# A change to a kernel

A Trainium2 kernel in raw Bass. Each change is traced through the code before it is run; then its result is given, and at the end why.

## The inputs

From the reference program:

~~~python
D_MODEL = 1024
BATCH = 1
SEQ = 256
DEPTH = 1
POOL_GROUPS = 4
POOL_WINDOWS = (2, 4, 8, 16)
POOL_GROUP_W = 128
POOL_W = POOL_GROUPS * POOL_GROUP_W
POOL_OUT_GROUP_W = D_MODEL // POOL_GROUPS
ATTN_HEADS = 16
HEAD_DIM = 64
ATTN_W = ATTN_HEADS * HEAD_DIM
Q_BLOCK = 128
N_BRANCH = 2
IN_W = POOL_W + 3 * ATTN_W + ATTN_HEADS + N_BRANCH * D_MODEL
PEER_HEADS = 8
N_KEYS = 128
N_EXPERTS = N_KEYS * N_KEYS
PEER_HALF = 128
PEER_KEY_DIM = 2 * PEER_HALF
PEER_TOPK = 16
TOK_CHUNK = 128
N_MOD = 6
EPS = 1e-6
NEG_INF = -1e30
SB_HEADS = 8
DIL_GROUPS = ((128, 1), (512, 4), (2048, 16))
DIL_HEADS_PER_GROUP = 4
N_DIL_GROUPS = len(DIL_GROUPS)
DIL_HEADS = DIL_HEADS_PER_GROUP * N_DIL_GROUPS
SB_WIDTH = SB_HEADS * HEAD_DIM
DIL_WIDTH = DIL_HEADS * HEAD_DIM
DIL_OUT_WIDTH = DIL_HEADS_PER_GROUP * HEAD_DIM
IN_COLS = 3 * SB_WIDTH + 3 * DIL_WIDTH + 2 * D_MODEL
ROPE_THETA = 10000.0
PEER_NKEYS = 128
PEER_EXPERTS = PEER_NKEYS * PEER_NKEYS
PEER_QDIM = 256
def setup_inputs(seed=0):
    out = dict(first_inputs(seed))
    for name, value in second_inputs(seed + 1).items():
        if name != "x":
            out[name + "_2"] = value
    return out
def setup_inputs(seed=0):
    import zlib
    import numpy as np
    out = dict(_drawn_inputs(seed))
    spreads = {}
    factors = {'norm1_g': 4.337,
     'pool_scale': 5.406,
     'norm2_g': 3.634,
     'b_ada_2': 6.018,
     'g_mix_2': 8.0,
     'g_ffn_2': 6.372,
     'g_final_2': 2.834}
    for name, (base, spread) in spreads.items():
        noise = np.random.default_rng([zlib.crc32(name.encode()), seed]).standard_normal(out[name].shape)
        drawn = base * np.exp(spread * noise) if base else spread * noise
        out[name] = __import__('jax').numpy.asarray(drawn.astype(out[name].dtype))
    for name, factor in factors.items():
        out[name] = (out[name] * factor).astype(out[name].dtype)
    return out
~~~

## The kernel

This version passes the check below. Parts that the changes do not touch are left out, as marked.

~~~python
from contextlib import ExitStack
import concourse.bass as bass
from concourse import mybir
F32 = mybir.dt.float32
U32 = mybir.dt.uint32
F32R = mybir.dt.float32r
ALU = mybir.AluOpType
ACT = mybir.ActivationFunctionType
AX = mybir.AxisListType.X
S = 256
D = 1024
KT = 8
# ... lines 13 to 19 left out
JG = 84
# ... lines 21 to 32 left out
PAIR0 = [sum(PAIRS[:i]) for i in range(16)]
N_PAIR = sum(PAIRS)
K_ID, K_ONE, K_IOTA, N_KC = 0, 128, 256, 384
K_P1 = 384
K_TRIF, K_ZERO, K_CAUS, K_BAND, K_SEL, K_FORM, N_P1 = 0, 512, 640, 768, 2816, 2824, 2828
K_P2 = K_P1 + N_P1
K_SM01, K_SNEG, K_TRII, K_PERM, K_COS, K_SIN, K_DIL, N_P2 = 0, 128, 256, 384, 512, 768, 1024, 2176
N_CONST = K_P2 + N_P2
W_POOLIN, W_F, W_Q, W_K, W_VV, W_GATE, W_OUT, W_WQ, W_U, W_V = 0, 4, 5, 13, 21, 29, 45, 53, 69, 197
# ... lines 42 to 47 stand in the diff
    DOT_AT.setdefault(46 + 2 * _m if _m < EARLY else JG - 1 + (_m - EARLY) * (NK - JG + 1) // (GK - EARLY), []).append(_m)
SUM_AT = {}
for _m in range(GK, N_GATHER):
    SUM_AT.setdefault(4 + (_m - GK) * 119 // GK, []).append(_m)
GELU_AT = 2
SQRT_AT = 14
RAW = [j >= JG - 1 or j in (5, 12, 19, 26, 33, 40) or j in range(45, 69, 2) or j in (71, 74, 77, 80) for j in range(NK)]
RAW_TILE = [any(RAW[j] and n == w + j for w in (W_U, W2_U) for j in range(NK)) for n in range(N_TILES)]
SPLIT = [RAW_TILE[:n + 1].count(False) for n in range(N_TILES)]
MODS = [0, 4, 1, 5, 2, 6, 3, 7] + list(range(8, 24))
N_START = 8
N_ROWS = 12
# ... lines 60 to 72 stand in the diff
    for j in range(NK):
        at = []
        for k in range(KT):
            if j >= JG:
                ks += 1
            if ks * NQ // (KT * (NK - 1 - JG)) > slots and slots <= NQ:
                at.append(k)
                slots += 1
        out.append(at)
    return out
SLOTS = u_slots()
SLOT0 = [sum(len(a) for a in SLOTS[:j]) for j in range(NK + 1)]
def gated_before(j):
    return max(SLOT0[j + 1] - 1, 0)
CHOICE = [80, 55] * 16 + [110, 150] + [105] * 8 + [55, 120] + [125, 125, 60, 125, 150, 125, 90] + [125, 125, 60, 125, 150, 125]
CHOSEN = {len(CHOICE) * o + 43: o for o in range(2)}
# ... lines 89 to 95 stand in the diff
            count += 1
        turns.append(count)
    return turns
TURNS = choice_turns()
def choose_steps(j):
    return TURNS[j]
WIDE = [not RAW[j] for j in range(NK)]
N_STEP = len(CHOICE)
def turn_of(step):
    return next(j for j in range(NK) if sum(TURNS[:j + 1]) > step)
PAIRED = [[turn_of(N_STEP * a + 31), min(turn_of(N_STEP * a + 34), JG - 2)] for a in range(2)]
EQUALS = [[turn_of(N_STEP * a + 43), min(turn_of(N_STEP * a + N_STEP - 1) + 1, JG - 2)] for a in range(2)]
POOL_ADDS = [WIDE[j] and not any(w[0] <= j <= w[1] for w in PAIRED + EQUALS) for j in range(NK)]
def added(blk, j):
    by = [WIDE[i] and POOL_ADDS[i] == POOL_ADDS[j] for i in range(NK)]
    return blk * sum(by) + sum(by[:j + 1])
def parted(blk, j):
    return blk * sum(WIDE) + sum(WIDE[:j + 1])
# ... lines 114 to 129 left out
    for blk in range(2):
# ... lines 131 to 146 left out
def times_done(blk, j):
    per = [gated_before(i) > 0 for i in range(NK)]
    return blk * sum(per) + sum(per[:j + 1])
# ... lines 150 to 154 left out
PART0 = [sum(len(parts_of(i)) for i in range(s)) for s in range(5)]
class Own:
    def __init__(self, e, sem):
        self.e, self.sem, self.n = e, sem, 0
# ... lines 159 to 168 left out
def two_block_kernel(nc, smalls, consts, fg1, fg2, cr1, cr2, x, wm1, wr1, win1, wf, wpool, wout1, wq1, sk1, u1, ur1, v1,
                     wr2, win2, wsb, wdil, wout2, wq2, sk2, u2, ur2, v2, out):
    with ExitStack() as ctx:
        def sb(name, shape, dt=F32):
            return ctx.enter_context(nc.sbuf_tensor(name, shape, dt))
        def sem(name):
            return ctx.enter_context(nc.semaphore(name))
# ... lines 176 to 183 left out
        KC = sb("KC", [128, N_KC])
        MC = sb("MC", [128, 96])
        GS = sb("GS", [128, 32])
        ST = sb("ST", [128, 48])
# ... lines 188 to 193 left out
        PB = [ctx.enter_context(nc.psum_tensor(f"PB{i}", [128, 512], F32)) for i in range(8)]
        s_small, s_x, s_kc, s_band = sem("s_small"), sem("s_x"), sem("s_kc"), sem("s_band")
        s_c2, s_wb, s_wd, s_out = sem("s_c2"), sem("s_wb"), sem("s_wd"), sem("s_out")
        s_fg = [sem("s_fg1"), sem("s_fg2")]
        s_slot = [sem(f"s_slot{i}") for i in range(NSLOT)]
        s_hi, s_lo, s_used = sem("s_hi"), sem("s_lo"), sem("s_used")
        s_pn = sem("s_pn")
        s_mdv = sem("s_mdv")
        s_silu, s_cond, s_mpe, s_mev, s_mcol, s_mod = sem("s_silu"), sem("s_cond"), sem("s_mpe"), sem("s_mev"), sem("s_mcol"), sem("s_mod")
        s_first = [sem(f"s_first{i}") for i in range(N_START)]
        s_chunk = [sem("s_chunk0"), sem("s_chunk1"), sem("s_chunk2")]
# ... lines 205 to 211 stand in the diff
        s_tr, s_gs, s_hv, s_hh, s_hl = sem("s_tr"), sem("s_gs"), sem("s_hv"), sem("s_hh"), sem("s_hl")
        s_dg, s_bp, s_bc, s_up, s_xu = sem("s_dg"), sem("s_bp"), sem("s_bc"), sem("s_up"), sem("s_xu")
        s_zv, s_za, s_fl, s_fo, s_zp = sem("s_zv"), sem("s_za"), sem("s_fl"), sem("s_fo"), sem("s_zp")
        s_pool, s_ro, s_form, s_hfree = sem("s_pool"), sem("s_ro"), sem("s_form"), sem("s_hfree")
        s_sc, s_nm, s_ex, s_sd = sem("s_sc"), sem("s_nm"), sem("s_ex"), sem("s_sd")
        s_tp, s_pt, s_pv, s_sg, s_y, s_ob = sem("s_tp"), sem("s_pt"), sem("s_pv"), sem("s_sg"), sem("s_y"), sem("s_ob")
        s_ev, s_ea, s_z, s_l1, s_lg, s_z2, s_az, s_be = (
            sem("s_ev"), sem("s_ea"), sem("s_z"), sem("s_l1"), sem("s_lg"), sem("s_z2"), sem("s_az"), sem("s_be"))
        s_raw, s_rot, s_rope, s_ps, s_os = sem("s_raw"), sem("s_rot"), sem("s_rope"), sem("s_ps"), sem("s_os")
        s_vs, s_vd = sem("s_vs"), sem("s_vd")
        s_br, s_bt, s_mt = sem("s_br"), sem("s_bt"), sem("s_mt")
# ... lines 223 to 248 left out
        ident = KC[:, K_ID:K_ID + 128]
        ones = KC[:, K_ONE:K_ONE + 128]
# ... lines 251 to 259 left out
        CRX = ar(15360, D)
# ... lines 261 to 343 left out
        def row_chunk(g):
            if g < 24:
                return ROWS1[:, ROW_SLOT[g], :, :]
            if g >= 24 + N_EARLY + N_MID:
                return ar(0, 2, D)
            return ROWS2[:, NEXT_SLOT[g], :, :] if g < 24 + N_EARLY else ROWS3[:, ROW_SLOT[g], :, :]
        def nth(g):
            return g if g < N_START else g - N_ROWS
        def chunk_landed(g):
            if g < N_START:
                return s_first[g], 16
            if 20 <= g < 24:
                return s_first[g - 20], 32
            if g >= 24 + N_EARLY + N_MID:
                return s_last, 16 * (g - 23 - N_EARLY - N_MID)
# ... lines 359 to 365 stand in the diff
            return PB[b], o, MR0[:, g, :] if g < N_START else MR4[:, g - 20, :]
        def chunk_source(g):
            return wm1[nth(g)].rearrange("u p (k n) -> p u k n", k=4)
        def dense(m):
            return HX[:, m, :].rearrange("p (s n) -> p s n", s=2)[:, :, 0:T]
        def both_parts(b):
            return PB[b][:, 0:2 * T].rearrange("p (s n) -> p s n", s=2)
        def row_source(g):
            return wr1[g - N_START] if g < 24 else wr2[g - 24]
        def sync_program(e):
# ... lines 376 to 381 left out
            def first_chunks(g0):
                for g in range(g0, g0 + 4):
                    e.dma_start(chunk(g), chunk_source(g)).then_inc(chunk_landed(g)[0], 16)
            first_chunks(0)
            for f, (kind, i) in enumerate(PLAN):
# ... lines 387 to 403 left out
                if (kind, i) == ("w", W_VV):
                    e.wait_ge(s_zp, 5)
                    e.dma_start(CRX, cr2).then_inc(s_crx, 16)
# ... lines 407 to 419 left out
                    e.dma_start(C2, consts[:, K_P2:K_P2 + N_P2]).then_inc(s_c2, 16)
                if (kind, i) == ("w", W2_GATE + 4):
                    e.wait_ge(s_ps, 4)
                    e.dma_start(WB, wsb.rearrange("(k p) n -> p k n", p=128)).then_inc(s_wb, 16)
                    e.wait_ge(s_rope, 6)
                    e.dma_start(WD, wdil.rearrange("(k p) n -> p k n", p=128)).then_inc(s_wd, 16)
            for a in range(2):
                e.wait_ge(s_fin, a + 1)
                e.dma_start(out.rearrange("(a p) d -> a p d", p=128)[a], OUT[:, a, :]).then_inc(s_out, 16)
            e.wait_ge(s_out, 32)
        def tensor_program(e):
            def busy(b, n):
                for _ in range(n):
                    e.matmul(PB[b][:, 0:128], ident, ones, start=True, stop=True)
            def three(o, ah, al, bh, bl, start, stop):
                e.matmul(o, ah, bh, start=start, stop=False)
                e.matmul(o, ah, bl, start=False, stop=False)
                return e.matmul(o, al, bh, start=False, stop=stop)
            def half(b, j, n, h0=None):
                wh, wl = (t.rearrange("p (k n) -> p k n", k=KT) for t in (hi(n), lo(n)))
                tile_ready(e, n)
                for k in range(KT):
                    if h0 is not None and k % 2 == 0:
                        e.wait_ge(s_hl, h0 + k // 2 + 1)
                    r = three(PB[b][:, 256 * j:256 * j + 256], wh[:, k, :], wl[:, k, :], HH[:, k, :], HL[:, k, :],
                              k == 0, k == KT - 1)
                r.then_inc(s_used, 1)
            def rows_half(bs, u, n, h0=None, step=2):
                wh, wl = (t.rearrange("p (k n) -> p k n", k=4) for t in (hi(n), lo(n)))
                tile_ready(e, n)
                for a, b in enumerate(bs):
                    tok = slice(128 * a, 128 * a + 128)
                    for k in range(4):
                        kk = 4 * u + k
                        if h0 is not None and kk % step == 0:
                            e.wait_ge(s_hl, h0 + kk // step + 1)
                        r = three(PB[b][:, 0:256], HH[:, kk, tok], HL[:, kk, tok], wh[:, k, :], wl[:, k, :],
                                  kk == 0, kk == KT - 1)
# ... lines 458 to 460 left out
            def columns(g):
                m = MODS[g]
                rows = chunk_sums(g)[2]
# ... lines 464 to 466 left out
                for j in range(2):
                    r = e.matmul(PB[0][:, 2 * m + j:2 * m + j + 1], rows[:, 128 * j:128 * j + 128], ones[:, 0:1],
                                 start=True, stop=True)
                r.then_inc(s_mcol, 1)
            def mod_chunk(g):
                w = chunk(g)
                ps, o, _ = chunk_sums(g)
                e.wait_ge(*chunk_landed(g))
# ... lines 475 to 486 left out
            def transposed(i):
                for a in range(2):
                    e.wait_ge(s_xa if a else s_xn, i + 1)
                    for k in range(KT):
                        o = 256 * (k // 4) + 128 * a
                        r = e.transpose(PB[4 + k % 4][:, o:o + 128], XN[:, a, 128 * k:128 * k + 128], ident)
                    r.then_inc(s_tr, 1)
                if i in (2, 3):
                    busy(3, 8)
            def bcast(i0, banks):
                for h in range(2):
                    b = banks[h]
                    for k in range(4):
                        kk = 4 * h + k
                        e.wait_ge(s_dg, 8 * i0 + kk + 1)
                        r = e.matmul(PB[b][:, 128 * k:128 * k + 128], ones, (DIAG if i0 else DIAG0)[kk], start=True,
                                     stop=True)
                        r.then_inc(s_bp, 1)
            def pool_in(c, u):
                n = W_POOLIN + 2 * u + c
                wh, wl = (t.rearrange("p (k n) -> p k n", k=4) for t in (hi(n), lo(n)))
                tile_ready(e, n)
                for a in range(2):
# ... lines 510 to 515 stand in the diff
                                  wl[:, k, :], (a, kk) == (0, 0), (a, kk) == (1, KT - 1))
                r.then_inc(s_used, 1)
            mod_chunk(0)
            mod_chunk(1)
            e.wait_ge(s_kc, 16)
# ... lines 521 to 526 stand in the diff
            columns(3)
            mod_chunk(4)
            pool_in(0, 0)
            mod_chunk(5)
            columns(4)
            columns(5)
            mod_chunk(6)
            pool_in(1, 0)
# ... lines 535 to 607 left out
            def weights(p):
                for m in range(2):
# ... lines 610 to 615 left out
                    for n in range(3):
                        r = e.transpose(PB[3 + m][:, 128 * n:128 * n + 128], sS[:, h % 6, 128 * n:128 * n + 128], ident)
# ... lines 618 to 679 left out
            def rows_out(c, u):
# ... lines 681 to 683 left out
                for a, b in enumerate(bs):
                    tok = slice(128 * a, 128 * a + 128)
                    for k in range(4):
                        kk = 4 * u + k
                        e.wait_ge(s_hl, 4 + kk + 1)
                        r = three(PB[b][:, 0:256], HH[:, kk, tok], HL[:, kk, tok], wh[:, k, :], wl[:, k, :],
                                  kk == 0, kk == KT - 1)
# ... lines 691 to 695 left out
            for c, u in OUT_ORDER:
                if (c, u) == (2, 0):
                    e.wait_ge(s_ob, 8)
                    e.wait_ge(s_sg, 8)
                if (c, u) == (3, 0):
                    e.wait_ge(s_up, 1)
                rows_out(c, u)
            for g in range(20, 24):
# ... lines 704 to 714 stand in the diff
            busy(6, 3)
# ... lines 716 to 721 stand in the diff
                for k in range(KT):
                    if k:
                        e.matmul(PB[b][:, 0:256], wl[:, k, :], HH[:, k, :], start=False, stop=False)
                    r = e.matmul(PB[b][:, :], wh[:, k, :], HX[:, k, :], start=k == 0, stop=k == KT - 1)
                    if k == 0:
                        e.matmul(PB[b][:, 0:256], wl[:, k, :], HH[:, k, :], start=False, stop=False)
                r.then_inc(s_used, 1)
            def peer(blk, n_q, n_u, n_v, h0):
# ... lines 730 to 746 left out
                for c in range(8):
                    if c < 3:
                        half(1 + c, 0, n_q + 2 * c, h0 if c == 0 else None)
                        half(1 + c, 1, n_q + 2 * c + 1)
                        if c == 0:
                            for k in range(KT):
                                r = e.transpose(PB[4 + k // 4][0:SP, 128 * (k % 4):128 * (k % 4) + 128], HT[:, k, T:S],
                                                ident)
# ... lines 755 to 775 left out
                for j in range(NK):
# ... lines 777 to 797 left out
                    for k in range(KT):
                        due = k in SLOTS[j]
                        if due or k == KT - 1 or (j, k) in ((JG - 1, 3), (NK - 1, 3)):
# ... lines 801 to 815 left out
                        if (j, k) == (JG - 1, 3):
                            e.wait_ge(s_top, 8 * blk + 8)
                            e.wait_ge(s_gi, 2 * blk + 2)
                            for s in range(3):
                                for a in range(2):
                                    r = e.transpose(PB[4 + s][:, 128 * a:128 * a + 128], GI[:, s, a, :], ident)
# ... lines 822 to 832 left out
                busy(0, 3)
                e.wait_ge(s_gm, NQ * (blk + 1))
                busy(0, 3)
# ... lines 836 to 847 left out
                def back(h):
                    for a in range(2):
                        for q in range(4):
                            e.wait_ge(s_yt, 8 * blk + 4 * h + q + 1)
                            r = e.transpose(PB[2 * h + a][:, 128 * q:128 * q + 128],
                                            YT[:, 4 * h + q, 128 * a:128 * a + 128], ident)
# ... lines 854 to 874 left out
            for n in range(1, 5):
                e.wait_ge(s_tx, n)
                busy(7, 3)
                e.wait_ge(s_tg, n)
                busy(7, 3)
            e.wait_ge(s_sq, 17)
            busy(7, 2)
            e.wait_ge(s_ms, 4)
            busy(7, 1)
            e.wait_ge(s_rt, 4)
            busy(7, 1)
            e.wait_ge(s_inv, 3)
            busy(7, 3)
# ... lines 888 to 904 left out
            def rows_both(b, u, n):
                wh, wl = (t.rearrange("p (k n) -> p k n", k=4) for t in (hi(n), lo(n)))
                tile_ready(e, n)
                for a in range(2):
                    tok = slice(128 * a, 128 * a + 128)
                    for k in range(4):
                        kk = 4 * u + k
                        r = three(PB[b][:, 256 * a:256 * a + 256], HH[:, kk, tok], HL[:, kk, tok], wh[:, k, :], wl[:, k, :],
                                  (a, kk) == (0, 0), (a, kk) == (1, KT - 1))
# ... lines 914 to 944 left out
            for c in range(3):
# ... lines 946 to 954 left out
                if c == 0:
                    e.wait_ge(s_lg, 6)
                    for h in range(8):
                        e.matmul(z0(h), triI, Lm0[:, pos(h), :], start=False, stop=False, skip_group_check=True)
                        e.matmul(z0(h)[:, 128:256], ones, Lm1[:, pos(h), :], start=False, stop=True, skip_group_check=True)
# ... lines 960 to 1006 left out
            def dilated_weights(s, which):
                for i in which:
# ... lines 1009 to 1013 left out
                    for n in range(3):
                        o = 384 * part + 128 * n
                        r = e.transpose(PB[3 + t % 2][:, 128 * n:128 * n + 128], sD[:, 2 * (s % 2) + m, o:o + 128], ident)
                    r.then_inc(s_tp, 1)
            def dilated_values(s):
# ... lines 1019 to 1023 left out
                for t in range(n):
                    g, kk = t // (1 + a), t % (1 + a)
                    for m in range(2):
                        h = 4 * g + 2 * P + m
                        r = e.matmul(PB[5][64 * m:64 * m + 64, 128 * a:128 * a + 128], vdN[:, kk, 64 * h:64 * h + 64],
# ... lines 1029 to 1053 left out
            dilated_values(3)
            branch_s(1)
            branch_s(2)
            e.wait_ge(s_os, 6)
            e.wait_ge(s_wd, 16)
            for k in range(3):
                branch_d(k)
            e.wait_ge(s_sg, 16)
# ... lines 1062 to 1067 stand in the diff
                if c:
                    e.wait_ge(s_up, 8 + (1, 3, 5)[c - 1])
                for u in range(2):
                    rows_half(bs, u, W2_OUT + 2 * c + u, 20 if c == 0 else None, 1)
            busy(7, 3)
            for n in (15, 16):
                e.wait_ge(s_xu, n)
                busy(7, 2)
            e.wait_ge(s_sq, 25)
            busy(7, 1)
            e.wait_ge(s_rt, 5)
            busy(7, 1)
            e.wait_ge(s_inv, 4)
            busy(7, 3)
            transposed(3)
            peer(1, W2_WQ, W2_U, W2_V, 28)
        def scalar_program(e):
            own = Own(e, s_a)
            filled = 0
            def fill(k, n=NW):
                nonlocal filled
                while filled < min(k + n, N_TILES):
# ... lines 1090 to 1096 left out
                    e.activation(hi(t), raw(("w", t), words(t)), ACT.Copy).then_inc(s_hi, 1)
            def copy(dst, src, done):
                e.activation(dst, src, ACT.Copy).then_inc(done, 1)
            def square(src, a, c, w, second=False):
                o = 8 + 8 * second + 4 * a + c
                junk = ar(21760 if second else 19712, 2, D)[:, a, w * c:w * c + w]
                return e.activation(junk, src, ACT.Square, accum_out=ST[:, o:o + 1])
# ... lines 1104 to 1106 left out
            def sqrt_table():
                e.activation(ST[:, 47:48], ones[:, 0:1], ACT.Sqrt)
            def norm_part(i, kp, mo, sh, gs):
                k = 2 * kp + 1
                e.wait_ge(s_tr, 2 * i + 2)
                e.wait_ge(s_gs, i + 4 if i else kp + 1)
                n = own.mark(e.activation(HT[:, k, :], PB[4 + k % 4][:, 256 * (k // 4):256 * (k // 4) + 256], ACT.Identity,
                                          bias=MC[:, mo + sh + k:mo + sh + k + 1], scale=GS[:, gs + k:gs + k + 1]))
                own.done(n)
                e.wait_ge(s_hv, 4 * i + kp + 1)
                e.activation(HH[:, 2 * kp:2 * kp + 2, :], HT[:, 2 * kp:2 * kp + 2, :], ACT.Copy).then_inc(s_hh, 1)
            def norm_mod(i, mo, sh, gs):
                own_h = [0] * 4
                def turned(kp):
                    k = 2 * kp + 1
                    own_h[kp] = own.mark(e.activation(
                        HT[:, k, :], PB[4 + k % 4][:, 256 * (k // 4):256 * (k // 4) + 256], ACT.Identity,
                        bias=MC[:, mo + sh + k:mo + sh + k + 1], scale=GS[:, gs + k:gs + k + 1]))
                def high(kp):
                    own.done(own_h[kp])
                    e.wait_ge(s_hv, 4 * i + kp + 1)
# ... lines 1128 to 1141 stand in the diff
            def chunk_out(g):
                ps, o, rows = chunk_sums(g)
                e.wait_ge(s_mpe, nth(g if g < N_START else g | 1) + 1)
                if g == 20:
                    e.wait_ge(s_hl, 12)
                copy(rows, ps[:, o:o + 256], s_mev)
            def chunk_in(g):
                e.dma_start(chunk(g), chunk_source(g)).then_inc(chunk_landed(g)[0], 16)
            def rows_in(g, done=0):
                if done:
                    e.wait_ge(s_mr, done)
                e.dma_start(row_chunk(g), row_source(g)).then_inc(chunk_landed(g)[0], 16)
# ... lines 1154 to 1188 left out
            e.activation(uT[:, :, 256:512], pair(2), ACT.Copy).then_inc(s_za, 2)
# ... lines 1190 to 1200 left out
            for h in range(2):
                e.wait_ge(s_pool, h + 1)
                e.activation(poT[:, 2 * h:2 * h + 2, :], pair(3 + h), ACT.Copy).then_inc(s_ro, 1)
# ... lines 1204 to 1216 left out
            def y_high(p):
# ... lines 1218 to 1222 left out
                e.activation(HH[:, p, :], yT[:, p, :], ACT.Copy).then_inc(s_hh, 1)
            for i in range(10):
                n = W_VV + 2 * i
                fill(n)
                if i < 8:
                    for m in range(2):
# ... lines 1229 to 1231 left out
                        for a, (s0, w) in enumerate(((0, 128), (128, 256))):
                            r = e.activation(sS[:, si, s0:s0 + w], sS[:, si, s0:s0 + w], ACT.Exp,
                                             bias=SX[:, 2, si, a:a + 1], accum_out=SX[:, 1, si, a:a + 1])
# ... lines 1235 to 1268 left out
            chunk_in(22)
            chunk_in(23)
            def out_proj(n0, x0):
                for c in range(4):
                    fill(n0 + 2 * c)
                    fill(n0 + 2 * c + 1)
                    if c == 0:
                        sqrt_table()
# ... lines 1277 to 1295 stand in the diff
                        square(X[:, a, 256 * c:256 * c + 256], a, c, 256).then_inc(s_sq, 1)
            root(1)
            scaled(XN, X, 1, 31)
            for g in range(20, 24):
                chunk_out(g)
# ... lines 1301 to 1306 stand in the diff
                        fill(n_q + 2 * c)
                        fill(n_q + 2 * c + 1)
                    if c == 0:
                        for h in range(2):
                            e.wait_ge(s_hr, 2 * blk + h + 1)
                            copy(HROW[0:SP, 512 * h:512 * h + 512], PB[4 + h][0:SP, :], s_hc)
                    if c == 1:
                        e.wait_ge(s_used, n_q + 2 * c + 2)
                        copy(qP[:, 2 * c:2 * c + 2, :], pair(1 + c % 3), s_qa)
                    if c >= 3:
                        for t in (2 * c, 2 * c + 1):
# ... lines 1318 to 1325 stand in the diff
                    nonlocal q_next
                    q = q_next
                    q_next += 1
                    i = q % 2
                    e.wait_ge(s_git, 3 * blk + 2)
                    if q >= 2:
                        e.wait_ge(s_gp, NQ * blk + q - 1)
                    for t in range(4):
# ... lines 1334 to 1337 left out
                def stage(n):
                    if n >= 4:
                        e.wait_ge(s_used, n_v + n - 3)
                    e.activation(HH[:, n % 4, 0:T], PG[:, V_ORDER[n], :], ACT.Copy).then_inc(s_ah, 1)
# ... lines 1342 to 1347 left out
                for j in range(NK):
                    if j and WIDE[j - 1]:
                        e.wait_ge(s_used, n_u + j)
                        b = 1 + (7 + j) % 3
                        if POOL_ADDS[j - 1]:
                            e.activation(PG[:, j - 1:j + 3:3, :], PB[b][:, 0:2 * T].rearrange("p (s n) -> p s n", s=2),
                                         ACT.Copy).then_inc(s_part, 1)
# ... lines 1355 to 1357 left out
                    if 2 <= j < JG and WIDE[j - 2]:
                        summed(j - 2)
                    if 1 <= j < JG and RAW[j - 1]:
                        unsplit(j - 1)
                    if j == JG - 1 and WIDE[j - 1]:
# ... lines 1363 to 1370 left out
                    if j == JG - 1:
# ... lines 1372 to 1375 left out
                    if j < JG - 1:
# ... lines 1377 to 1385 left out
                    if j >= JG - 1:
# ... lines 1387 to 1399 left out
                for n in range(NK - NW):
                    stage(n + 2)
                    fill(n_v + n)
                    if blk == 0 and n == 12:
                        e.wait_ge(s_cr, 32)
                        e.activation(CR[1], CR[1], ACT.Silu).then_inc(s_silu, 1)
# ... lines 1406 to 1412 left out
                for c in range(KT):
                    e.wait_ge(s_fp, 8 * blk + c + 1)
                    e.wait_ge(s_mod, 10 if blk else 7)
                    e.activation(YT[:, c, :], PB[c][:, T:T + S], ACT.Copy, scale=gate[:, c:c + 1]).then_inc(s_yp, 1)
# ... lines 1417 to 1424 left out
            peer(0, W_WQ, W_U, W_V, ACT.Gelu, MC[:, 40:48])
# ... lines 1426 to 1448 left out
            for c in range(3):
# ... lines 1450 to 1453 left out
                e.activation(qdT[:, 2 * c:2 * c + 2, :], pair(6 + c % 2), ACT.Copy, scale=0.125).then_inc(s_raw, 1)
# ... lines 1455 to 1472 left out
            for c in range(3):
# ... lines 1474 to 1478 left out
                for i in range(max(3 * c - 3, 0), 3 * c):
# ... lines 1480 to 1482 left out
                    if i < 4:
                        n = own.mark(e.activation(dst[:, :, 128:256], bank_z(i)[:, :, 128:256], ACT.Copy))
# ... lines 1485 to 1496 left out
            for i in range(8):
                s, u = i // 2, 2 * i + 1
                fill(W2_GATE + 2 * i)
                if i % 2 == 0:
                    for m in range(2):
                        si, L = 2 * (s % 2) + m, 384 * (1 + half_rows(s))
                        e.wait_ge(s_nm, 16 + 2 * s + m + 1)
                        e.activation(sD[:, si, 0:L], sD[:, si, 0:L], ACT.Exp, bias=ST[:, 16 + 2 * si:17 + 2 * si],
                                     accum_out=ST[:, 24 + 2 * si:25 + 2 * si]).then_inc(s_ex, 1)
                else:
                    dilated_turned(s, range(2))
# ... lines 1508 to 1514 stand in the diff
            fill(W2_GATE + 16)
            e.wait_ge(s_used, W2_OUT)
            for k in range(KT):
                e.wait_ge(s_mt, k + 1)
                e.activation(HH[:, k:k + 1, :], mT[:, k:k + 1, :], ACT.Copy).then_inc(s_hh, 1)
            bcast(1, (0, 6))
            out_proj(W2_OUT, 8)
# ... lines 1522 to 1524 left out
            peer(1, W2_WQ, W2_U, W2_V, ACT.Gelu_apprx_tanh, MC[:, 88:96])
            for a in range(2):
                root(5 + a, a, a + 1)
        def vector_program(e):
# ... lines 1529 to 1542 left out
                return e.tensor_scalar(dst[:, a, :], src[:, a, :], ST[:, col:col + 1], None, ALU.mult)
            def add_bias(mo, b_col, c0, c1):
                e.tensor_tensor(MC[:, mo + c0:mo + c1], PB[0][:, c0:c1], SM[:, b_col + c0:b_col + c1], ALU.add).then_inc(s_mod, 1)
            def add_rows(c0, c1, b_col, n):
                e.tensor_tensor(MC[:, c0:c1], MC[:, c0:c1], SM[:, b_col:b_col + c1 - c0], ALU.add).then_inc(s_mod, n)
            def row_sum(g, j):
                w, c = row_chunk(g)[:, j, :], 2 * g + j
                if j == 0:
# ... lines 1551 to 1558 stand in the diff
                    r.then_inc(s_mr if g < 24 else s_mdv, 1)
            row_next = [0]
            def row_sums(n):
                for _ in range(n):
                    row_sum(N_START + row_next[0] // 2, row_next[0] % 2)
                    row_next[0] += 1
            def conditions(c_col):
                e.wait_ge(s_small, 16)
# ... lines 1567 to 1589 left out
            def norm_mod(i, mo, sh, g_col, gs, h0, mod):
                if i:
                    e.wait_ge(s_mod, mod)
                    e.scalar_tensor_tensor(out=GS[:, gs:gs + 8], in0=MC[:, mo + sh + 8:mo + sh + 16], scalar=1.0,
                                           in1=SM[:, g_col:g_col + 8], op0=ALU.add, op1=ALU.mult).then_inc(s_gs, 1)
                def turned(kp):
                    k = 2 * kp
                    o = 256 * (k // 4)
                    e.tensor_scalar(HT[:, k, :], PB[4 + k % 4][:, o:o + 256], GS[:, gs + k:gs + k + 1],
                                    MC[:, mo + sh + k:mo + sh + k + 1], ALU.mult, ALU.add).then_inc(s_hv, 1)
                def low(kp):
                    ks = slice(2 * kp, 2 * kp + 2)
                    e.wait_ge(s_hh, h0 + kp + 1)
                    e.tensor_tensor(HL[:, ks, :], HT[:, ks, :], HH[:, ks, :].bitcast(F32), ALU.subtract).then_inc(s_hl, 1)
                if i:
                    e.wait_ge(s_tr, 2 * i + 2)
                    e.wait_ge(s_gs, i + 4)
                    turned(0)
                    turned(1)
                    low(0)
                    turned(2)
                    low(1)
                    turned(3)
# ... lines 1613 to 1615 left out
                for kp in range(4):
                    k = 2 * kp
                    both = (slice(k, k + 2), slice(8 + k, 10 + k))
                    e.wait_ge(s_mcol, k + 2)
                    for cs in both:
                        r = e.tensor_tensor(MC[:, cs], PB[0][:, cs], SM[:, C_B1 + cs.start:C_B1 + cs.stop], ALU.add)
                    r.then_inc(s_mod, 1)
                    e.wait_ge(s_mod, kp + 1)
                    e.scalar_tensor_tensor(out=GS[:, k:k + 2], in0=MC[:, both[1]], scalar=1.0,
                                           in1=SM[:, g_col + k:g_col + k + 2], op0=ALU.add, op1=ALU.mult).then_inc(s_gs, 1)
                    e.wait_ge(s_tr, 2)
                    e.wait_ge(s_gs, kp + 1)
                    turned(kp)
                    low(kp)
                    if kp < 3:
                        fill(0, kp + 1)
            def bcast(i0, col):
                if i0:
                    e.wait_ge(s_bp, 8 * i0)
                for kk in range(8):
                    e.tensor_scalar((DIAG if i0 else DIAG0)[kk], ident, col[:, kk:kk + 1], None, ALU.mult).then_inc(s_dg, 1)
# ... lines 1637 to 1646 left out
            e.tensor_reduce(SEL[:, :], ident.rearrange("p (g t) -> p t g", t=SP), AX, ALU.add).then_inc(s_sel, 1)
# ... lines 1648 to 1713 left out
            for i in range(10):
# ... lines 1715 to 1749 left out
                if i == 8:
                    e.wait_ge(s_mod, 5)
                    bcast(0, MC[:, 16:24])
# ... lines 1753 to 1769 left out
            def update(c, bs, pn, used, x0, bc):
                cs = slice(256 * c, 256 * c + 256)
                for a, b in enumerate(bs):
# ... lines 1773 to 1777 left out
                    if x0 + 2 * c + a >= 2:
                        e.wait_ge(s_xu, x0 + 2 * c + a - 1)
                    e.tensor_tensor(UP[:, a, :], PB[b][:, 0:256], BC[:, cs], ALU.mult).then_inc(s_up, 1)
                    e.wait_ge(s_up, x0 + 2 * c + a + 1)
                    e.tensor_tensor(X[:, a, cs], X[:, a, cs], UP[:, a, :], ALU.add).then_inc(s_xu, 1)
# ... lines 1783 to 1899 left out
            def peer(blk, n_q, n_u, n_v, gate):
                for c in range(8):
                    if c < 3:
                        fill(n_q + 2 * c)
                        fill(n_q + 2 * c + 1)
                    if c in (0, 2):
                        e.wait_ge(s_used, n_q + 2 * c + 2)
                        copy(qP[:, 2 * c:2 * c + 2, :], pair(1 + c % 3), s_qv)
                    if c >= 3:
                        for t in (2 * c, 2 * c + 1):
                            fill(n_q + t)
# ... lines 1911 to 1918 stand in the diff
                    if q >= 2:
                        e.wait_ge(s_gp, NQ * blk + q - 1)
                    for t in range(4):
                        c = 4 * q + t
                        r = e.tensor_scalar(OH[:, i, 1, t, :], iota, GIT[:, 2, c:c + 1], GIT[:, 0, c:c + 1],
                                            ALU.is_equal, ALU.mult)
                    r.then_inc(s_ov, 1)
                def gated(q, n):
# ... lines 1927 to 1962 left out
                    r.then_inc(s_spent, 1)
                for j in range(NK):
                    if j and WIDE[j - 1] and not POOL_ADDS[j - 1]:
                        e.wait_ge(s_part, parted(blk, j - 1))
                        e.tensor_tensor(PG[:, j - 1, :], PB[1 + (7 + j) % 3][:, 0:T], PG[:, j - 1, :],
                                        ALU.add).then_inc(s_sum, 1)
                    if j >= JG - 1:
                        fill(n_u + j)
# ... lines 1971 to 1976 stand in the diff
                    if j == JG - 1:
                        for _ in steps:
                            pass
                        own.done(own.n)
                        chosen(blk)
                        e.wait_ge(s_git, 3 * blk + 3)
                        one_hots(0)
                    for n in range(len(SLOTS[j])):
# ... lines 1985 to 1996 left out
                        times(NK - 1)
                    for m in DOT_AT.get(j, ()):
                        gathered(m)
                e.wait_ge(s_used, n_v)
                e.wait_ge(s_act, NK * blk + NK)
                e.wait_ge(s_gm, NQ * (blk + 1))
                e.wait_ge(s_tm, times_done(blk, NK - 1))
                for n in range(NK - NW):
# ... lines 2005 to 2012 stand in the diff
                stage(NK - 1)
                fill(n_v + NK - NW)
                def moved(i):
                    a, cs = i % 2, slice(512 * (i // 2), 512 * (i // 2) + 512)
                    e.wait_ge(s_xt, 4 * blk + i + 1)
                    e.tensor_tensor(X[:, a, cs], PB[i][:, :], X[:, a, cs], ALU.add).then_inc(s_tx, 1)
                def gained(i):
# ... lines 2020 to 2039 left out
            peer(0, W_WQ, W_U, W_V, MC[:, 40:48])
# ... lines 2041 to 2062 left out
            late_next = [24 + N_EARLY]
            def late_sums():
                for j in range(2):
                    row_sum(late_next[0], j)
# ... lines 2067 to 2175 left out
                        si = 2 * (s % 2) + m
                        e.wait_ge(s_ex, 16 + 2 * s + m + 1)
                        soft_div(si, [sD[:, si, 0:384 * (1 + a)]])
                fill(W2_GATE + 2 * i + 1)
                late_sums()
                if i == 4:
                    e.wait_ge(s_pv, 10)
                    copy(oD[:, 0, :], PB[5][:, 0:256], s_os)
# ... lines 2184 to 2190 stand in the diff
            e.wait_ge(s_sg, 16)
            for k in range(KT):
                b = BRANCH[k]
                e.wait_ge(s_br, k + 1)
                e.tensor_tensor(mT[:, k, :], PB[b][:, 0:256], gsT[:, k, :], ALU.mult).then_inc(s_bt, 1)
                e.tensor_tensor(gdT[:, k, :], PB[b][:, 256:512], gdT[:, k, :], ALU.mult).then_inc(s_bt, 1)
                e.wait_ge(s_bt, 2 * k + 2)
                e.tensor_tensor(mT[:, k, :], mT[:, k, :], gdT[:, k, :], ALU.add).then_inc(s_mt, 1)
# ... lines 2199 to 2208 left out
            peer(1, W2_WQ, W2_U, W2_V, MC[:, 88:96])
# ... lines 2210 to 2213 left out
        def gpsimd_program(e):
            def peer(blk, ur, v):
# ... lines 2216 to 2230 left out
                def beside(o, j0, j1):
                    for j in range(j0, j1):
# ... lines 2233 to 2235 left out
                        if o:
                            gathers(N_BUF + sum(len(DOT_AT.get(i, ())) for i in range(j + 1)))
# ... lines 2238 to 2268 left out
                                r.then_inc(s_em, 1)
                    if o == 0:
                        e.wait_ge(s_pk, blk + 1)
                        for g in range(128 // SP):
                            e.dma_start(SPX[SP * g:SP * g + SP, :, :], PK[128 - SP:128, g, :, :]).then_inc(s_sx, 16)
                        e.wait_ge(s_sx, 16 * (128 // SP) * (blk + 1))
                        gathers(N_BUF)
                gathers(N_GATHER)
# ... lines 2277 to 2310 stand in the diff
        with nc.Block() as block:
            block.sync(sync_program)
            block.tensor(tensor_program)
            block.scalar(scalar_program)
            block.vector(vector_program)
            block.gpsimd(gpsimd_program)
def constants():
    import numpy as np
# ... lines 2319 to 2361 left out
def kernel(**inputs):
# ... lines 2363 to 2376 left out
    def rows(w):
# ... lines 2378 to 2386 left out
    arrays = {
# ... lines 2388 to 2391 left out
        "wm1": halves(i["w_mod"][0])[[0, 4, 1, 5, 2, 6, 3, 7, 20, 21, 22, 23]], "wr1": rows(i["w_mod"][0][:, 2048:5120]),
# ... lines 2393 to 2398 left out
        "wr2": rows(i["w_ada_2"][0]),
# ... lines 2400 to 2415 left out
~~~

## The check

Each version is built for the chip and then run in the instruction-level simulator with its race detector on. The run must end, and the outputs must be finite and agree with the reference within bounds. A version can fail by a data race, a semaphore race, a deadlock, NaN or inf, wrong values, a read of memory that it has not written, or a refusal by the build. The simulator fills memory that was never written with NaN and refuses most reads of bytes that still belong to an earlier tile.

## Change 1, to the kernel above

~~~diff
--- before.py
+++ after.py
@@ -42,6 +42,10 @@
 W2_Q, W2_K, W2_QD, W2_VS, W2_KD, W2_VD, W2_GATE, W2_OUT, W2_WQ, W2_U, W2_V = (
     325, 329, 333, 339, 343, 349, 355, 371, 379, 395, 523)
 N_TILES = 651
+N_EARLY = 8
+N_MID = 8
+NEXT_SLOT = {24: 1, 25: 2, 26: 0, 27: 3, 28: 0, 29: 1, 30: 2, 31: 3}
+ROW_AT = {1 + 3 * i: (28 + i // 2, i % 2) for i in range(8)}
 EARLY = 12
 DOT_AT = {}
 for _m in range(GK):
@@ -60,13 +64,6 @@
 ROW_SLOT = {N_START + i: i % 3 if i < 11 else 0 for i in range(N_ROWS)}
 ROW_SLOT.update({24 + i: i % 2 for i in range(24)})
 ROW_LAND = {g: sum(ROW_SLOT[h] == s for h in ROW_SLOT if h <= g) for g, s in ROW_SLOT.items()}
-N_EARLY = 8
-N_MID = 8
-N_PROD = 4
-NEXT_SLOT = {24: 1, 25: 2, 26: 1, 27: 2, 28: 0, 29: 3, 30: 1, 31: 2}
-NEXT_LAND = {g: sum(NEXT_SLOT[h] == NEXT_SLOT[g] for h in NEXT_SLOT if h <= g) for g in NEXT_SLOT}
-def summed_before(g):
-    return g - 24 - N_PROD
 OUT_ORDER = [(0, 0), (1, 0), (0, 1), (1, 1), (2, 0), (2, 1), (3, 0), (3, 1)]
 def u_slots():
     out, ks, slots = [], 0, 0
@@ -89,7 +86,8 @@
 def choice_turns():
     work, turns, n, total = CHOICE * 2, [], 0, 0
     for j in range(NK):
-        share, count = sum(work) * min(j + 1, JG - 2) / (JG - 2), 0
+        rows = 130 * sum(i <= j for i in ROW_AT)
+        share, count = (sum(work) + 130 * len(ROW_AT)) * min(j + 1, JG - 2) / (JG - 2) - rows, 0
         while n < len(work) and total + work[n] <= share + 1e-6:
             total += work[n]
             n += 1
@@ -205,7 +203,6 @@
         s_late, s_last = [sem("s_late0"), sem("s_late1")], sem("s_last")
         s_cr, s_mr = sem("s_cr"), sem("s_mr")
         s_crx, s_next = sem("s_crx"), [sem(f"s_next{i}") for i in range(4)]
-        s_prod, s_msum = sem("s_prod"), sem("s_msum")
         s_sq, s_ms, s_rt, s_xn = sem("s_sq"), sem("s_ms"), sem("s_rt"), sem("s_xn")
         s_xa = sem("s_xa")
         s_inv = sem("s_inv")
@@ -359,7 +356,7 @@
             if g >= 24 + N_EARLY:
                 return s_late[ROW_SLOT[g]], 16 * ((g - 24 - N_EARLY) // 2 + 1)
             if g >= 24:
-                return s_next[NEXT_SLOT[g]], 16 * NEXT_LAND[g]
+                return s_next[NEXT_SLOT[g]], 16 * (1 + g // 28)
             return s_chunk[ROW_SLOT[g]], 16 * ROW_LAND[g]
         def chunk_sums(g):
             b, o = (1 + g % 3, 0) if g < 4 else (3, 0) if g < N_START else (2 + (g - 20) // 2, 256 * (g % 2))
@@ -510,6 +507,8 @@
                     tok = slice(128 * a, 128 * a + 128)
                     for k in range(4):
                         kk = 4 * u + k
+                        if (c, a) == (0, 0) and kk in (2, 4):
+                            busy(2 if kk == 2 else 3, 4)
                         if kk % 2 == 0:
                             e.wait_ge(s_hl, kk // 2 + 1)
                         r = three(PB[1 + c][:, 256 * a:256 * a + 256], HH[:, kk, tok], HL[:, kk, tok], wh[:, k, :],
@@ -521,6 +520,7 @@
             columns(0)
             columns(1)
             transposed(0)
+            busy(3, 10)
             mod_chunk(2)
             mod_chunk(3)
             columns(2)
@@ -704,11 +704,12 @@
                 mod_chunk(g)
             e.wait_ge(s_xu, 6)
             busy(6, 3)
-            for n in (7, 8):
-                e.wait_ge(s_xu, n)
-                busy(6, 2)
+            e.wait_ge(s_xu, 7)
+            busy(6, 3)
+            e.wait_ge(s_xu, 8)
+            busy(6, 4)
             e.wait_ge(s_sq, 9)
-            busy(6, 1)
+            busy(6, 2)
             e.wait_ge(s_rt, 2)
             busy(6, 1)
             e.wait_ge(s_inv, 2)
@@ -716,6 +717,7 @@
             transposed(1)
             for g in range(20, 24):
                 columns(g)
+            busy(3, 3)
             def whole(b, n):
                 wh, wl = (t.rearrange("p (k n) -> p k n", k=KT) for t in (hi(n), lo(n)))
                 tile_ready(e, n)
@@ -1062,6 +1064,9 @@
             for k in range(3, KT):
                 branch_s(k)
                 branch_d(k)
+            for n in (14, 15):
+                e.wait_ge(s_bt, n)
+                busy(1, 3)
             e.wait_ge(s_bt, 16)
             bcast(1, (0, 6))
             for c, bs in enumerate([(1, 2), (3, 1), (2, 3), (1, 2)]):
@@ -1128,14 +1133,9 @@
                     e.activation(HH[:, 2 * kp:2 * kp + 2, :], HT[:, 2 * kp:2 * kp + 2, :], ACT.Copy).then_inc(s_hh, 1)
                 e.wait_ge(s_tr, 2 * i + 2)
                 e.wait_ge(s_gs, i + 4)
-                turned(0)
-                turned(1)
-                high(0)
-                turned(2)
-                high(1)
-                turned(3)
-                high(2)
-                high(3)
+                for kp in range(4):
+                    turned(kp)
+                    high(kp)
             def scaled(dst, src, i, col):
                 e.wait_ge(s_inv, i + 1)
                 e.activation(dst[:, 1, :], src[:, 1, :], ACT.Copy, scale=ST[:, col:col + 1]).then_inc(s_xa, 1)
@@ -1277,19 +1277,9 @@
                     for a in range(2):
                         e.wait_ge(s_xu, x0 + 2 * c + a + 1)
                         square(X[:, a, 256 * c:256 * c + 256], a, c, 256).then_inc(s_sq, 1)
-            e.wait_ge(s_crx, 16)
-            e.activation(CRX, CRX, ACT.Silu).then_inc(s_silu, 1)
             sqrt_table()
-            def product_sum(g):
-                e.wait_ge(s_prod, g - 23)
-                for j in range(2):
-                    w, c = row_chunk(g)[:, j, :], 2 * g + j
-                    r = e.activation(w, w, ACT.Copy, accum_out=MC[:, c:c + 1])
-                r.then_inc(s_msum, 1)
             for i, (c, u) in enumerate(OUT_ORDER):
                 fill(W_OUT + i + 1, NW if i < 7 else 2)
-                if i in (5, 6):
-                    product_sum(19 + i)
                 if u:
                     for a in range(2):
                         e.wait_ge(s_xu, 2 * c + a + 1)
@@ -1301,6 +1291,8 @@
             norm_mod(1, 0, 24, 8)
             fill(W_WQ)
             fill(W_WQ + 1)
+            e.wait_ge(s_crx, 16)
+            e.activation(CRX, CRX, ACT.Silu).then_inc(s_silu, 1)
             def peer(blk, n_q, n_u, n_v, gelu, gate):
                 for c in range(8):
                     if c < 3:
@@ -1318,8 +1310,6 @@
                             fill(n_q + t)
                             e.wait_ge(s_used, n_q + t + 1)
                             copy(qP[:, t, :], PB[1 + t % 3][:, 256:512], s_qc)
-                            if blk == 0 and t in (6, 8):
-                                product_sum(23 + t // 2)
                 step = 0
                 q_next = 0
                 def one_hots():
@@ -1508,7 +1498,7 @@
                 fill(W2_GATE + u)
                 if i % 2:
                     e.wait_ge(s_used, W2_GATE + u + 1)
-                    e.wait_ge(s_mdv, summed_before(24 + N_EARLY + N_MID))
+                    e.wait_ge(s_mdv, N_EARLY + N_MID)
                     for p, dst in ((i - 1, gsT), (i, gdT)):
                         e.activation(dst[:, i - 1:i + 1, :], pair(6 + p % 2), ACT.Sigmoid).then_inc(s_sg, 1)
                     dilated_turned(s, range(2, len(parts_of(s))))
@@ -1551,8 +1541,8 @@
                     e.wait_ge(*chunk_landed(g))
                 if (g, j) == (N_START, 0):
                     e.wait_ge(s_cr, 16)
-                if (g, j) in ((24 + N_PROD, 0), (24 + N_EARLY, 0)):
-                    e.wait_ge(s_silu, 1 if g < 24 + N_EARLY else 2)
+                if (g, j) in ((24, 0), (24 + N_EARLY, 0)):
+                    e.wait_ge(s_silu, 1 if g == 24 else 2)
                 by = CRX if 24 <= g < 24 + N_EARLY else CR[g // 24]
                 r = e.tensor_tensor_reduce(w, w, by, 1.0, 0.0, ALU.mult, ALU.add, MC[:, c:c + 1])
                 if j:
@@ -1911,8 +1901,8 @@
                             e.wait_ge(s_qc, 10 * blk + t - 5)
                             e.tensor_tensor(qP[:, t, :], PB[1 + t % 3][:, 0:256], qP[:, t, :], ALU.add).then_inc(s_qv, 1)
                             if blk == 0 and t in (7, 9, 11, 13):
-                                row_sum(28 + (t - 7) // 2, 0)
-                                row_sum(28 + (t - 7) // 2, 1)
+                                row_sum(24 + (t - 7) // 2, 0)
+                                row_sum(24 + (t - 7) // 2, 1)
                 steps = choose(blk)
                 def one_hots(q):
                     i = q % 2
@@ -1971,6 +1961,8 @@
                     if blk == 0 and j == 16:
                         e.wait_ge(s_mcol, nth(24))
                         add_bias(0, C_B1, 40, 48)
+                    if blk == 0 and j in ROW_AT:
+                        row_sum(*ROW_AT[j])
                     for _ in range(choose_steps(j)):
                         next(steps, None)
                     fill(n_u + j)
@@ -2005,8 +1997,7 @@
                     stage(n + 2)
                     fill(n_v + n)
                     if blk == 0 and n == 12:
-                        e.wait_ge(s_mdv, N_EARLY - N_PROD)
-                        e.wait_ge(s_msum, N_PROD)
+                        e.wait_ge(s_mdv, N_EARLY)
                         add_rows(48, 48 + 2 * N_EARLY, C_B2, 2)
                     for m in SUM_AT.get(n, ()):
                         gathered(m)
@@ -2184,7 +2175,7 @@
             e.wait_ge(s_pv, 12)
             copy(oD[:, 1, :], PB[5][:, 0:256], s_os)
             fill(W2_GATE + 16)
-            e.wait_ge(s_mdv, summed_before(48))
+            e.wait_ge(s_mdv, 24)
             add_rows(48 + 2 * N_EARLY, 96, C_B2 + 2 * N_EARLY, 1)
             e.wait_ge(s_mod, 10)
             bcast(1, MC[:, 64:72])
@@ -2277,34 +2268,20 @@
             e.wait_ge(s_y, 8)
             def load(g):
                 e.dma_start(row_chunk(g), row_source(g)).then_inc(chunk_landed(g)[0], 16)
-            def products(g):
-                e.wait_ge(*chunk_landed(g))
-                for j in range(2):
-                    w = row_chunk(g)[:, j, :]
-                    r = e.tensor_tensor(w, w, CRX, ALU.mult)
-                r.then_inc(s_prod, 1)
             load(24)
             load(25)
-            e.wait_ge(s_silu, 1)
-            products(24)
-            products(25)
-            for g in (26, 27):
-                e.wait_ge(s_msum, g - 25)
-                load(g)
-            products(26)
-            products(27)
             e.wait_ge(s_mcol, nth(24))
-            load(28)
-            load(29)
-            for g in (30, 31):
-                e.wait_ge(s_msum, g - 27)
+            load(26)
+            load(27)
+            for g, done in ((29, 1), (30, 2), (28, 3), (31, 4)):
+                e.wait_ge(s_mdv, done)
                 load(g)
             peer(0, ur1, v1)
             for g in range(24 + N_EARLY, 48):
                 if g < 24 + N_EARLY + N_MID:
-                    e.wait_ge(s_mdv, summed_before(max(24 + N_EARLY, g - 1)))
+                    e.wait_ge(s_mdv, max(N_EARLY, g - 25))
                 else:
-                    e.wait_ge(s_mdv, summed_before(g))
+                    e.wait_ge(s_mdv, g - 24)
                     e.wait_ge(s_ps, 4)
                 e.dma_start(row_chunk(g), row_source(g)).then_inc(chunk_landed(g)[0], 16)
             peer(1, ur2, v2)
~~~

### Trace

1. Hunks in order.
 - `N_EARLY`/`N_MID` move up. New `NEXT_SLOT`, `ROW_AT`. `N_PROD`, `NEXT_LAND`, `summed_before` removed.
 - `choice_turns` charges 130 per row sum.
 - `s_prod`, `s_msum` removed. `chunk_landed` for g 24..31 becomes `16 * (1 + g // 28)`.
 - `busy` added or enlarged: banks 2/3 in `pool_in`, 3 after `transposed(0)`, 6 after the out projection, 3 after the columns, 1 after the branches.
 - Scalar `norm_mod` order. `product_sum` removed. Silu of `CRX` later.
 - Vector: silu wait, row sums 24..27 at t=7..13, 28..31 at `ROW_AT` turns. `s_mdv` thresholds change.
 - GpSimd: `products` removed, load order new.

2. Slots. g=24,25,26,27 go to 1,2,0,3; 28,29,30,31 go to 0,1,2,3. Each slot is used twice. `1 + g // 28` is 1 for 24..27 and 2 for 28..31, so the targets are 16 and 32. The counts match the DMAs.

3. Are slots overwritten before being summed? The GpSimd loop is `for g, done in ((29, 1), (30, 2), (28, 3), (31, 4))`. Slot 1 needs 24 summed, which is `s_mdv` 1; slot 2 needs 25, value 2; slot 0 needs 26, value 3; slot 3 needs 27, value 4. All four match the vector's order 24,25,26,27 at t=7,9,11,13. The second DMA on each `s_next` is issued only after the first was consumed, so no wait is met by a mixture of increments.

4. Can these waits form a cycle? `load(26)` waits for `s_mcol` 12 (`nth(24)` = 12). Eight plus four columns give 12, and `columns(20..23)` precedes the tensor `peer`. Vector t=7 waits `s_silu` 1, which scalar issues after `norm_mod(1, ...)` and before its `peer`. `s_crx` comes from sync at W_VV. GpSimd now enters `peer` only after the t=13 sum. The t≤13 work printed uses `s_used`, `s_qc` and `s_qv`, and its row sums use `s_silu` and `s_next`, whose loads GpSimd issues before its peer; nothing printed there waits for GpSimd's peer. No cycle is visible.

5. Row sums in turns. `ROW_AT` = 1:(28,0), 4:(28,1), 7:(29,0), ..., 16:(30,1), 19:(31,0), 22:(31,1). Order ascends, and `if j == 0` takes the landing wait before each pair. `s_mdv` reaches 8 after turn 22. `(g, j) in ((24, 0), (24 + N_EARLY, 0))` waits 1 at 24 and 2 at 32; the second Silu is at n==12. `add_rows(48, 64)` waits `s_mdv` 8, and columns 2g+j = 48..63 are all written by the vector now. At j=16 `add_bias` touches 40..47 only.

6. Later thresholds. g=32,33: `max(8, g-25)` = 8. g=34: 9, meaning 32 is summed, which is its slot-0 predecessor. g=39: 14. g=40: 16, g=47: 23. The scalar wait of 16 and the vector wait of 24 equal 8+8 and 24 chunks. The old values were four lower throughout because four chunks bypassed `s_mdv`. The printed uses are consistent.

7. `choice_turns`. CHOICE sums to 2160+260+840+175+800+710 = 4945; twice is 9890, plus 1040 is 10930, or 133.29 per turn. j=0: share 133.29 fits 80 only. j=1: 266.6-130 = 136.6 fits 80+55. Growth stays positive (3.3 on row turns). At j=81 the share is 10930-1040 = 9890, so every step is issued by JG-2. Half 0 ends at (4945+1040)/133.29 = 44.9, turn 44, before the first dot at 46. Step 43 falls at turn 33, so EQUALS[0] = [33, 45]. PAIRED[0] = [24, 26]. POOL_ADDS, `added` and `parted` are derived from the same tables, so counts follow. The hidden `beside` bounds are not shown.

8. Does `busy` in `pool_in` damage a bank? u=0, kk=2: bank 2. It held chunk 1, whose rows `columns(1)` used; `pool_in(1, 0)` starts bank 2 later. u=1, kk=4: bank 3, used by chunks 2 and 4..7. Could chunk 7 still be uncopied, with the order after `pool_in(1, 0)` hidden? `pool_in(0, 1)` waits `s_hl` 4 at kk=6, which needs `s_mcol` 8, so `columns(7)` must be issued earlier on the tensor queue or the passing kernel would hang. Its source rows come from the bank-3 copy. The open group of c=1 sits in bank 2, so clearing bits in bank 3 harms nothing.

9. Other `busy`. Bank 3 after `transposed(0)`: its first user is `mod_chunk(2)`, later. Bank 6 was already used at those places, and `transposed(1)` rewrites it with start afterwards. Bank 3 after `columns(23)`: chunks 22 and 23 were copied for those columns, provided the hidden lines 464-466 hold the `s_mev` wait; `half` on bank 3 follows.

10. Bank 1 at `s_bt` 14 and 15. Vector increments 2k+1 and 2k+2, so at 14 banks of k≤6 are free, while k=7 may still be read until 16. A collision needs `BRANCH[7]` == 1. `BRANCH` is in left-out lines, so this stays open; the skill page on PSUM makes it an error if so, since a TensorE write and a VectorE read of one bank and quadrant collide.

11. Scalar `norm_mod`: turned(0), high(0) needs `s_hv` 1; high(1) needs 2. Vector does turned 0 and 1, then low(0) on `s_hh` 1, turned(2), low(1) on `s_hh` 2, turned(3). Scalar high(2) needs `s_hv` 3, available after low(0); high(3) needs 4, available after low(1). It runs through. Scalar reads banks 5 and 7, vector 4 and 6.

12. `CRX` and ROWS2 now live until turn 22 rather than t=13. Does anything overwrite them? `CRX` is arena 15360..16383; the square junk starts at 19712. The raw-to-Silu delay lies inside its old lifetime. Late loads to `ar(0, 2, D)` come after `s_mdv` 16. Gathers follow `s_pk`; if that comes from the choice half that reaches step 43 at turn 33, they are past turn 22. Whether `PG` or the choice buffers overlap ROWS2 is in left-out lines. Operands of the moved `tensor_tensor_reduce` are the same SBUF forms as before.

13. Weighing: slots, counts and queue orders all close. The riskiest new accesses are the row sums of 28..31 during the U turns, ordered by `s_next` 32 and by `e.wait_ge(s_mdv, done)`, with aliasing unseen; next is `busy(1, 3)` before `s_bt` 16. Neither shows a fault in the printed lines, so a pass is forecast; were it to fail, a data race would be the likeliest form.

Verdict before the run: it passes the check (chance of passing: 77 in 100).

### Result

The version passed the check. It also gave the right result on a Trainium2 chip.

## Why change 1 passed

A near version failed with a data race:

~~~text
PsumBankConflict: PSUM bank conflict (core 0): DVE READ(PB0) and the earlier PE WRITE(PB0) both use PSUM bank 0, partitions 0-31, and nothing orders them: the earlier instruction is PE instruction #37 and engine DVE is only synchronized with PE instructions through #20.
Prior Instruction I-1446 :  PE Matmult out=[dt.float32@PB0_set+128:[[512, 128], [1, 128]]] in=[dt.float32@KC_set+128:[[384, 128], [1, 128]], dt.float32@KC_set:[[384, 128], [1, 128]]] start_tensor_calc=True stop_tensor_calc=True tile_size=(128, 128) tile_position=(0, 0) 
[cut]
~~~

From that version to this one:

~~~diff
--- before.py
+++ after.py
@@ -426,7 +426,7 @@
             e.wait_ge(s_out, 32)
         def tensor_program(e):
-            def busy(b, n, o=0):
+            def busy(b, n):
                 for _ in range(n):
-                    e.matmul(PB[b][:, o:o + 128], ident, ones, start=True, stop=True)
+                    e.matmul(PB[b][:, 0:128], ident, ones, start=True, stop=True)
             def three(o, ah, al, bh, bl, start, stop):
                 e.matmul(o, ah, bh, start=start, stop=False)
@@ -509,5 +509,5 @@
                         kk = 4 * u + k
                         if (c, a) == (0, 0) and kk in (2, 4):
-                            busy(0, 4, 128)
+                            busy(2 if kk == 2 else 3, 4)
                         if kk % 2 == 0:
                             e.wait_ge(s_hl, kk // 2 + 1)
@@ -521,5 +521,5 @@
             columns(1)
             transposed(0)
-            busy(0, 10, 128)
+            busy(3, 10)
             mod_chunk(2)
             mod_chunk(3)
~~~

The tightest place is the filler matmuls near the start, which write PSUM while other engines read it. VectorE reads bank 0 in its first `norm_mod` with `PB[0][:, cs]`, after `e.wait_ge(s_mcol, k + 2)`. That wait covers the `columns` matmuls and nothing the tensor queue issues after them.

The near version filled bank 0: `busy(0, 10, 128)` after `transposed(0)` and `busy(0, 4, 128)` in `pool_in`. Its message names a matmult from `ident` and `ones` to `PB0_set+128`, PE #37, against a DVE read of PB0, with DVE synchronized only through #20. The offset 128 identifies a `busy` call. Of the two it is, by its number #37, the one after `transposed(0)`. Disjoint columns do not help: the message and the skill page on PSUM both decide by bank and partitions or quadrant, and the page says that the chip does not arbitrate.

This version writes `busy(3, 10)` and `busy(2 if kk == 2 else 3, 4)`. After `transposed(0)`, bank 3 has no earlier printed user; `mod_chunk(2)` follows on the same queue. In `pool_in`, bank 2 held chunk 1, and bank 3 held chunks 2 and 4 to 7. Their copies must be ordered before the filler by the wait in `columns`, whose lines are left out; the clean run supports it.

The trace in hindsight. The forecast was right. Steps 8 and 9 decided it by following banks 2 and 3, but never said that bank 0 is the one VectorE reads then. Step 11 is false: "high(0) needs `s_hv` 1; high(1) needs 2", and 3 and 4 after; with i = 1, `4 * i + kp + 1` gives 5, 6, 7, 8. Its "`s_hh` 1" and "`s_hh` 2" leave out the offset `h0` of `e.wait_ge(s_hh, h0 + kp + 1)` in the same way. The order still runs through. Steps 8, 9, 10 and 12 rested on left-out lines. The clean run settles for the checker the `BRANCH` doubt of step 10 and the aliasing doubt of step 12. The recounted sums in step 7 hold: 4945, 10930, turns 33 and 44.

To carry over. When filler matmuls are added or moved to another PSUM bank, list every other engine's reads and writes of that whole bank around that point and check each of them: either the filler is issued after a wait covering it, or it comes after a wait that covers the filler. Unused columns of a bank being read are not safe.
